# A change to a kernel

A Trainium2 kernel in raw Bass. Each change is traced through the code before it is run; then its result is given, and at the end why.

## The inputs

From the reference program:

~~~python
D_MODEL = 2048
BATCH = 1
SEQ = 256
DEPTH = 1
DEC_BATCH = 8
DEC_SEQ = 4
PAST_LEN = 1024
PAGE_SIZE = 128
HEAD_DIM = 128
N_MIX_HEADS = D_MODEL // HEAD_DIM
MEM_HEADS = 4
FOX_HEADS = (N_MIX_HEADS - MEM_HEADS) // 2
HGRN_HEADS = N_MIX_HEADS - MEM_HEADS - FOX_HEADS
FOX_W = FOX_HEADS * HEAD_DIM
HGRN_W = HGRN_HEADS * HEAD_DIM
MEM_W = MEM_HEADS * HEAD_DIM
MIX_W = FOX_W + HGRN_W + MEM_W
IN_W = 3 * FOX_W + FOX_HEADS + 4 * HGRN_W + MEM_W
MEM_TOKENS = 256
Q_BLOCK = 128
HGRN_CHUNK = 64
N_GROUPS = 4
EXPERTS_PER_GROUP = 8
N_EXPERTS = N_GROUPS * EXPERTS_PER_GROUP
EXPERT_FF = D_MODEL // 4
TOP_K = 2
MOE_BLOCK = 128
EPS = 1e-6
FOX_FORGET_BIAS = 2.0
kernel_name = 'hymba_fox_hgrn2_hier_moe_step'
~~~

The reference program's inputs, by name, type and shape:

~~~text
x_prompt: float32 [1, 256, 2048]
x_sample: float32 [8, 4, 2048]
cache_fox_k: float32 [1, 80, 128, 6, 128]
cache_fox_v: float32 [1, 80, 128, 6, 128]
cache_fox_logf: float32 [1, 80, 128, 6]
cache_mem_k: float32 [1, 8, 256, 4, 128]
cache_mem_v: float32 [1, 8, 256, 4, 128]
state_hgrn: float32 [1, 8, 6, 128, 128]
page_table: int32 [8, 8]
mem_prompt: float32 [1, 256, 2048]
g_attn_norm: float32 [1, 2048]
w_in: float32 [1, 2048, 5894]
b_fox_f: float32 [1, 6]
g_fox_q: float32 [1, 128]
g_fox_k: float32 [1, 128]
lb_logits: float32 [2, 768]
g_hgrn_out: float32 [1, 128]
g_mem_norm: float32 [1, 2048]
w_mem_kv: float32 [1, 2048, 1024]
g_mem_q: float32 [1, 128]
g_mem_k: float32 [1, 128]
w_out: float32 [1, 2048, 2048]
g_ffn_norm: float32 [1, 2048]
w_router_group: float32 [1, 2048, 4]
b_router_group: float32 [1, 4]
w_router_expert: float32 [1, 2048, 32]
b_router_expert: float32 [1, 32]
w_gate_e: float32 [1, 32, 2048, 512]
w_up_e: float32 [1, 32, 2048, 512]
w_down_e: float32 [1, 32, 512, 2048]
~~~

## The kernel

This version passes the check below. Parts that the changes do not touch are left out, as marked.

~~~python
from contextlib import ExitStack
import concourse.bass as bass
from concourse import mybir
D = 2048
P = 128
KC = D // P
SEQ = 256
NB, NL = 8, 4
NS = NB * NL
T = SEQ + NS
TILES = [(0, P), (P, P), (SEQ, NS)]
MEM = 256
HF, HG, HM = 6, 6, 4
FW, MW = HF * P, HM * P
IN_W = 7 * FW + HF + MW
FF_COL = 3 * FW
NPG, PG = 8, 128
POOL = 80
# ... lines 19 to 22 left out
NE, NG, EPG = 32, 4, 8
# ... lines 24 to 28 left out
HQ, HFG, HI, HGT, FQ, FK, FV, MQ = 0, 6, 12, 18, 24, 30, 36, 42
NBLK = 46
NN = HF + HF + HM + HM + HG
SLOTS = 32
XQ = P // SLOTS
QUADS = NE // XQ
GROUPS = 6
FRONT = 4480
# ... lines 37 to 39 left out
def build(nc, x_prompt, x_sample, cache_fox_k, cache_fox_v, cache_fox_logf, cache_mem_k, cache_mem_v,
# ... lines 41 to 47 left out
    ds = bass.ds
# ... lines 49 to 52 left out
    w_out_d = w_out[0].rearrange("(k p) n -> p k n", p=P)
# ... lines 54 to 58 left out
    w_rg_d = w_router_group[0].rearrange("(k p) n -> p k n", p=P)
    w_re_d = w_router_expert[0].rearrange("(k p) n -> p k n", p=P)
# ... lines 61 to 63 left out
    v_pages = cache_fox_v[0].rearrange("g t h d -> g t (h d)")
    ctx = ExitStack()
    with ctx:
# ... lines 67 to 69 left out
        def sem(name):
            return ctx.enter_context(nc.semaphore(name))
        ident = sb("ident", [P, P])
        ones = sb("ones", [P, P])
# ... lines 74 to 85 left out
        one_t = sb("one_t", [P, 1])
        lbw = sb("lbw", [P, 6, HG])
        gq = sb("gq", [P, 5])
        ssq = sb("ssq", [P, 8])
        rstd = sb("rstd", [P, 8])
        b_f = sb("b_f", [HF, 1])
        G_ATT, G_MEM, G_FFN = cols[:, 0:KC], cols[:, KC:2 * KC], cols[:, 2 * KC:3 * KC]
# ... lines 93 to 95 left out
        arena = sb("arena", [P, 45888])
        def view(off, *dims):
            n = 1
            for d in dims:
                n *= d
            a = arena[:, off:off + n]
            if len(dims) == 2:
                return a.rearrange("p (a b) -> p a b", b=dims[1])
            if len(dims) == 3:
                return a.rearrange("p (a b c) -> p a b c", b=dims[1], c=dims[2])
            return a
        RAW = 0
        CAT = RAW + NBLK * T
        MRAW = CAT + KC * T
        MTOK = MRAW + 8 * MEM
        TOK = MTOK + 2 * 1024
        WORK = TOK + 9 * FW
        raw = view(RAW, NBLK, T)
# ... lines 114 to 117 left out
        cat = view(CAT, KC, T)
# ... lines 119 to 121 left out
        ktok, vtok = (view(TOK + n * 3 * FW, 3, FW) for n in range(2))
# ... lines 123 to 135 left out
        front = sb("front", [P, FRONT])
# ... lines 137 to 154 left out
        s_in = [view(MTOK + n * NB * P, NB, P) for n in range(2)]
        ktil = in_front(P, 3, P)
        parity = sb("parity", [P, 2])
# ... lines 158 to 166 stand in the diff
        mk_in = view(MRAW, 2, MW)
# ... lines 168 to 177 stand in the diff
        HSC = TOK + 3 * D
        UNIT5 = HSC + 3 * D
        YT = UNIT5 + UNIT
        FREE = YT + KC * T
# ... lines 182 to 196 left out
        hT = view(FREE, FB, P)
        hS = view(FREE + FB * P, FFW)
# ... lines 199 to 206 stand in the diff
            nonlocal LATE
            n = 1
            for d in dims:
                n *= d
            LATE += n
            assert LATE <= LATE_END
            return view(LATE - n, *dims)
        logits = late(3, NG + NE)
        b_rt = late(NG + NE)[0:1]
# ... lines 216 to 218 left out
        c1g = late(3, NE)
        slot_of = late(3, NE)
        iota1 = late(SLOTS)
# ... lines 222 to 230 stand in the diff
        g_hT = view(HSC, FB, T)
        gbc = view(HSC + FB * T, T)
        gcol = view(FREE, 3, P)
# ... lines 234 to 237 left out
        PARTS = [(t, c) for t in range(3) for c in range(4)]
        LAST_PARTS = [(t, c) for c in range(4) for t in range(3)]
# ... lines 240 to 245 stand in the diff
            t, c, m = HTF[f]
            return PS[:, 4 * (f % 2), :].rearrange("p (c t) -> p c t", c=m)[:, :, 0:TILES[t][1]]
        q_fox = sb("q_fox", [P, HF * 36])
        q_mem = sb("q_mem", [P, HM, 32])
# ... lines 250 to 255 left out
        ptab_row = sb("ptab_row", [1, NB * NPG], i32)
# ... lines 257 to 267 left out
        after_page = sb("after_page", [NB * HF, NPG])
        sq = in_front(P, 2, T)
        hn_r = in_front(P, T)
# ... lines 271 to 276 stand in the diff
        cols_set = sem("cols_set")
        gains_set = sem("gains_set")
# ... lines 279 to 290 left out
        hn_sum = sem("hn_sum")
# ... lines 292 to 311 left out
        out_done = sem("out_done")
# ... lines 313 to 320 stand in the diff
        h_rstd = sem("h_rstd")
        h_scl = sem("h_scl")
        ht_filled = sem("ht_filled")
# ... lines 324 to 330 stand in the diff
        unit_in = [sem(f"unit_in{n}") for n in range(6)]
        group_in = unit_in[0:3]
        moe_prep = sem("moe_prep")
# ... lines 334 to 336 left out
        overflow_set = sem("overflow_set")
# ... lines 338 to 344 stand in the diff
        xg_drained = sem("xg_drained")
# ... lines 346 to 384 left out
        gate_done = sem("gate_done")
# ... lines 386 to 395 left out
        pa_out = sem("pa_out")
# ... lines 397 to 400 left out
        kt_filled = sem("kt_filled")
        kt_act = sem("kt_act")
        kt_dve = sem("kt_dve")
        q_clear = sem("q_clear")
        q_set = sem("q_set")
        d_scored = sem("d_scored")
        v_in, V_IN0 = (v_loaded, s_loaded[0]), (0, 16 * HG // 2)
# ... lines 408 to 413 left out
        d_ot = sem("d_ot")
        d_t = sem("d_t")
        d_tc = sem("d_tc")
        d_pv = sem("d_pv")
        d_out = sem("d_out")
        dve_step = sem("dve_step")
        NORM = [(mem_tok_in[:, 0], P, 3), (mem_tok_in[:, 1], P, 4),
# ... lines 421 to 425 left out
        NORMS = [(raw[:, FQ + h, :], T, 0) for h in range(HF)] + [(raw[:, FK + h, :], T, 1) for h in range(2)] + \
                [(mraw[:, h, :], MEM, 3) for h in range(HM)] + [(raw[:, FK + h, :], T, 1) for h in range(2, HF)]
        NA = len(NORMS)
# ... lines 429 to 432 left out
        SUMS = [range(4 * q, 4 * q + 4) for q in range(4)] + [range(NA, NA + 4), range(NA + 4, NA + 6), range(NB0, NN)]
# ... lines 434 to 436 left out
        SPREAD = [range(4 * q, 4 * q + 4) for q in range(4)] + [range(n, n + 2) for n in (NB0, NB0 + 2, NA, NA + 2, NA + 4)]
# ... lines 438 to 451 stand in the diff
            g, w = 2 * (i // 3), i % 3
# ... lines 453 to 455 left out
        UNITS = [(True, h, qb) for h in range(HF) for qb in range(2)] + \
                [(False, h, qb) for h in range(HM) for qb in range(2)]
        NU = len(UNITS)
# ... lines 459 to 471 left out
        def _(sp):
# ... lines 473 to 514 left out
            no = 0
# ... lines 516 to 522 stand in the diff
                no += 1
            sp.wait_ge(lft_drained, 1)
            sp.dma_start(fox_logf_p[0, 0].rearrange("(a t) h -> t a h", t=P), lftok[:, 0:2, :]).then_inc(out_done, 16)
            sp.dma_start(fox_logf_s[0].rearrange("b l h -> (b l) h"), lftok[0:NS, 2, :]).then_inc(out_done, 16)
            no += 2
            sp.dma_start(ptab_row[:, :], page_table.rearrange("(a b) g -> a (b g)", a=1)).then_inc(ptrow_in, 16)
            sp.wait_ge(ptrow_in, 16)
            def load_key_page(b, g, first=False):
                page = sp.value_load(ptab_row[0:1, ds(b * NPG + g, 1)], min_val=0, max_val=POOL - 1)
                if not first:
                    sp.wait_ge(kt_filled, b * KU + (3 * (g // 2) + 3 - KU))
                sp.dma_start(kpage[g], k_pages[ds(page, 1)].rearrange("g t n -> t (g n)")).then_inc(k_in[g], 16)
            def load_mem_keys(b, first=False):
                if not first:
                    sp.wait_ge(kt_filled, b * KU)
# ... lines 538 to 571 stand in the diff
                             src[ds(p * XQ + x, 1), g % 2].rearrange("e p k n -> p (e k) n")).then_inc(group_in[g % 3], 16)
# ... lines 573 to 580 left out
            def ring_loads(p, last=False):
# ... lines 582 to 592 left out
                if last:
# ... lines 594 to 610 stand in the diff
                for x in (0, 2, 3, 1):
# ... lines 612 to 617 left out
            def expert_loads(e, first=False):
                for c in range(2):
# ... lines 620 to 627 left out
                    for q in range(2):
                        sp.dma_start(wu_u[c][:, 8 * q:8 * q + 8, :],
                                     w_up_r[ds(e, 1), q, :, :, cols].rearrange("e p k n -> p (e k) n")).then_inc(unit_in[2 * c + 1], 16)
                for c in range(2):
# ... lines 632 to 634 left out
                    sp.dma_start(wd_u[c], w_down_d[ds(e, 1), :, :, cols].rearrange("e p k n -> p (e k) n")).then_inc(unit_in[4 + c], 16)
# ... lines 636 to 642 stand in the diff
                sp.wait_ge(part_added, (QUADS + NE) * NPART)
            for n, (t, c) in enumerate(LAST_PARTS):
                w = TILES[t][1]
                sp.wait_ge(part_added, (QUADS - 1) * NPART + n + 1)
                sp.dma_start(y_tok_d[t][:, c * 512:(c + 1) * 512], h_tok[0:w, t, c * 512:(c + 1) * 512]).then_inc(h_out, 16)
            sp.wait_ge(h_out, 16 * NPART)
        @block.gpsimd
        def _(pool):
# ... lines 651 to 719 left out
            states_out(HG - 1)
            pool.wait_ge(stp_out, 16 * HG)
            for n in range(2):
# ... lines 723 to 747 stand in the diff
            act.wait_ge(consts_set, 5)
            act.wait_ge(ssq_clear, 1)
            for group in ((0, 1), (2, 3, 4)):
                for n in group:
                    src, m, c = NORM[n]
# ... lines 753 to 760 left out
                for n in group:
                    src, m, c = NORM[n]
# ... lines 763 to 927 left out
            def key_out(b, i):
                act.wait_ge(kt_filled, b * KU + (i + 1))
                dst = key_unit(i)[1]
# ... lines 931 to 937 left out
            def probs_out(b):
                act.wait_ge(d_t, b + 1)
                act.activation(dprobT[:, 3:5, :], PS[:, 5, 0:MEM].rearrange("p (a r) -> p a r", r=P), ACT.Copy).then_inc(d_tc, 1)
            def outputs_out(b):
                act.wait_ge(d_pv, b + 1)
# ... lines 943 to 948 stand in the diff
                act.wait_ge(d_scored, b + 1)
                for i in range(0, KU, 2):
# ... lines 951 to 953 left out
                        decode_exp(b)
# ... lines 955 to 977 stand in the diff
            def scale_rows(t, w):
                act.activation(by_half(h_scaled[0:w, t, :]), in_halves(h_tok[0:w, t, :]), ACT.Copy,
# ... lines 980 to 1009 left out
        def _(dve):
# ... lines 1011 to 1238 left out
            dve.memset(q_fox[:, :], 0.0).then_inc(q_clear, 1)
            dve.memset(q_mem[:, :, :], 0.0).then_inc(q_clear, 1)
            dve.tensor_copy(same_row.rearrange("p (a r) -> p a r", a=4),
                            strip_sum[:, :].rearrange("p (a r) -> p a r", a=1).to_broadcast([P, 4, 32])).then_inc(q_clear, 1)
            dve.wait_ge(q_clear, 3)
# ... lines 1244 to 1253 stand in the diff
                dve.tensor_copy(dst, PS[:, key_bank(b, i), :].rearrange("p (h t) -> p h t", h=dst.shape[1])).then_inc(kt_dve, 1)
            def decode_max(b):
                dve.wait_ge(d_scored, b + 1)
                dve.tensor_reduce(part_max[:, :], PS[:, 4, 0:256 + NS], AX.X, ALU.max, negate=True).then_inc(d_max, 1)
                dve.tensor_reduce(nmax[:, 3:4], PS[:, 5, 0:MEM], AX.X, ALU.max, negate=True).then_inc(d_max, 1)
# ... lines 1259 to 1287 left out
            for b in range(NB):
# ... lines 1289 to 1291 left out
                for i in range(1, KU, 2):
# ... lines 1293 to 1298 left out
                        if b:
                            heads_out(b - 1)
# ... lines 1301 to 1338 stand in the diff
            el = logits[:, :, NG:NG + NE].rearrange("p t (g e) -> p t g e", g=NG)
            def bc(a, n):
                return a.to_broadcast([P, 3, n])
            first = rw[:, :, 40:48]
            for n in range(EPG):
                ins = dve.memset(first[:, :, n:n + 1], float(EPG - n))
# ... lines 1345 to 1364 left out
            for n, o in enumerate((o1, o2)):
                c = choice[:, :, n, :].rearrange("p t (g e) -> p t g e", g=NG)
                for g in range(NG):
                    ins = dve.tensor_tensor(c[:, :, g, :], o, bc(g1[:, :, g:g + 1], EPG), ALU.mult)
# ... lines 1369 to 1376 left out
            for t, (t0, w) in enumerate(TILES):
                ins = dve.tensor_tensor(slot_of[0:w, t, :], chosen[0:w, t, :], PS[0:w, 5, t * NE:(t + 1) * NE], ALU.mult)
# ... lines 1379 to 1405 left out
            def pair_dve(p, first=False, last=False):
# ... lines 1407 to 1409 left out
                for t in range(3):
                    ins = dve.tensor_tensor(pick_gate[:, t, :, :], pick_tok[:, t, :, :],
# ... lines 1412 to 1443 left out
            n_past = dve.value_load(overflow[0:1, 0:1], min_val=0, max_val=2 * T)
            with dve.If(n_past > 0):
                dve.wait_ge(part_added, QUADS * NPART)
# ... lines 1447 to 1453 stand in the diff
                for n, s in enumerate((hs_done, md_filled)):
                    dve.memset(rw[:, :, n:n + 1], 0.0).then_inc(s, 1)
                with dve.Fori(0, NE) as e:
                    dve.wait_ge(g_filled, e + QUADS)
                    dve.tensor_copy(gcol[:, :, :], over[:, :, ds(e, 1)].to_broadcast([P, 3, P])).then_inc(gcol_set, 1)
# ... lines 1459 to 1472 left out
        def _(pe):
# ... lines 1474 to 1477 left out
            def tokens_transposed(f):
                n, c, m = FILLS[f]
                src, w, _ = NORM[n]
# ... lines 1481 to 1758 left out
            pe.wait_ge(pa_out, NU)
            def key_in(b, i):
                pages = key_unit(i)[0]
                for g in pages:
# ... lines 1763 to 1770 stand in the diff
                    elif pages:
                        src = kpage[pages[a % 2]][:, (4 + a // 2) * P:(5 + a // 2) * P]
                    else:
                        h = 2 * (i - 12) + a // 2
                        src = mk_in[:, a % 2, h * P:(h + 1) * P]
                    last = pe.transpose(PS[:, key_bank(b, i), a * P:(a + 1) * P], src, ident[:, :])
                last.then_inc(kt_filled, 1)
            def strip(j):
                return slice(32 * j, 32 * j + 32)
            def decode_scores(b):
# ... lines 1781 to 1788 left out
                for h in range(HF):
                    for j in range(4):
                        pe.matmul(PS[strip(j), 4, 0:256], q_fox[:, 32 * h:32 * h + 32], keysT[:, h, 256 * j:256 * j + 256],
                                  start=(h == 0), stop=False)
                for j in range(4):
# ... lines 1794 to 1800 stand in the diff
                    pe.matmul(PS[strip(j), 4, 256:256 + NS], rep, no_keys[:, :], start=True, stop=True)
                for j in range(HM):
                    last = pe.matmul(PS[strip(j), 5, 0:MEM], q_mem[:, j, :], mkeysT[:, j, :], start=True, stop=True)
                last.then_inc(d_scored, 1)
# ... lines 1805 to 1820 left out
            def decode_values(b):
                pe.wait_ge(d_tc, b * 2 + 2)
                pe.wait_ge(v_in[b % 2], V_IN0[b % 2] + 128 * (b // 2 + 1))
                pe.wait_ge(mv_loaded, MV0 + 16 * (b + 1))
                if b:
                    pe.wait_ge(d_out, b)
# ... lines 1827 to 1836 stand in the diff
                        last = pe.matmul(PS[strip(j), 7, 256:384], dprobT[:, 3 + a, strip(j)], mv_in[:, a, j * P:(j + 1) * P],
                                         start=(a == 0), stop=(a == 1))
                last.then_inc(d_pv, 1)
            def decode_heads(b):
                pe.wait_ge(d_oc, b + 1)
                pe.wait_ge(d_rcp, b + 1)
                for h in range(HF):
# ... lines 1844 to 1849 stand in the diff
            for b in range(NB):
                for i in range(KU):
# ... lines 1852 to 1855 left out
                    if i == 4:
# ... lines 1857 to 1907 stand in the diff
                o = PS[0:w, 5, t * NE:(t + 1) * NE]
                for a in range(t):
                    pe.matmul(o, ones[:, 0:w], chosen[:, a, :], start=(a == 0), stop=False)
# ... lines 1911 to 1920 left out
            def scatter(p, parts, last_pair=False):
                for n in parts:
# ... lines 1923 to 1930 left out
                    t0, w = TILES[t]
                    pe.matmul(PS[0:w, 2 + n % 4, :], gate_slot[:, t0:t0 + w], yslot[:, c * 512:(c + 1) * 512],
                              start=True, stop=True).then_inc(part_filled, 1)
            def pair_pe(p, first=False, last_pair=False):
# ... lines 1935 to 1969 left out
                for k in range(FB):
                    if last_pair and k >= 2:
                        src = hS[:, k * P:(k + 1) * P]
                    else:
                        src = hS[:, :].rearrange("p (q f k) -> p q k f", q=2, k=2)[:, k // 2, k % 2, :]
# ... lines 1975 to 2017 left out
            n_past = pe.value_load(overflow[0:1, 0:1], min_val=0, max_val=2 * T)
# ... lines 2019 to 2030 stand in the diff
                        last = pe.matmul(PS[:, 6, t0:t0 + w], gcol[0:w, t, :], ident[0:w, 0:w], start=True, stop=True)
# ... lines 2032 to 2045 left out
                    for n, (u, t, c) in enumerate(GPARTS):
# ... lines 2047 to 2049 left out
                        t0, w = TILES[t]
# ... lines 2051 to 2056 left out
N_ROWS_OUT = 8
# ... lines 2058 to 2079 left out
~~~

## The check

Each version is built for the chip and then run in the instruction-level simulator with its race detector on. The run must end, and the outputs must be finite and agree with the reference within bounds. A version can fail by a data race, a semaphore race, a deadlock, NaN or inf, wrong values, a read of memory that it has not written, or a refusal by the build. The simulator fills memory that was never written with NaN and refuses most reads of bytes that still belong to an earlier tile.

## Change 1, to the kernel above

~~~diff
--- before.py
+++ after.py
@@ -158,9 +158,15 @@
         strip_sum = sb("strip_sum", [P, 32])
         probs = view(RAW, 2, SEQ)
         probsT = view(RAW + 2 * SEQ, 2, 2, P)
-        kpage = [view(TOK + (6 + g) * FW, FW) for g in range(3)] + [view(RAW + 1024 + g * FW, FW) for g in range(5)]
-        vpage = [[view(WORK + (4 + g) * FW, FW) for g in range(NPG)],
-                 [view(MTOK + 5 * MEM + g * FW, FW) for g in range(6)] + [view(RAW + FV * T + g * FW, FW) for g in range(2)]]
+        K_EARLY = 5
+        kpage = [view(RAW + 4096, FW), view(RAW + FV * T, FW), view(RAW + FV * T + FW, FW), front[:, 0:FW], front[:, 1504:1504 + FW]] + \
+                [view(RAW + 4096 + g * FW, FW) for g in (1, 2, 3)]
+        VRING = 12
+        vring = [view(WORK + s * FW, FW) for s in range(VRING)]
+        def vpage(b, g):
+            return vring[(NPG * b + g) % VRING]
+        vnew = view(TOK + 8 * FW, FW)
+        qk_new = view(RAW, 16, NS)
         keysT = view(WORK + 12 * FW, HF, PAST)
         dprob = view(WORK + 12 * FW + HF * PAST, 256 + NS)
         same_row = view(WORK + 12 * FW + HF * PAST + 256 + NS, P)
@@ -168,10 +174,10 @@
         mv_in = view(MRAW + 2 * MW, 2, MW)
         mkeysT = view(MRAW + 4 * MW, HM, MEM)
         mprob = view(MRAW + 4 * MW + HM * MEM, MEM)
-        dprobT = view(4864, 5, P)
-        dout = view(4864 + 5 * P, FW + P)
-        wo_slot = [view(o, KC, 256) for o in (RAW, WORK, WORK + 4096)]
-        attnT = view(WORK + 16384, 2, T)
+        dprobT = view(MTOK + 1280, 5, P)
+        dout = view(RAW + MQ * T, FW + P)
+        wo_hgrn = [view(o, HG, 512) for o in (RAW + 1024, RAW + 7168)]
+        wo_rest = [view(o, HF + HM, 512) for o in (RAW + 1024, WORK + 9472, WORK, WORK + 9472)]
         h_tok = view(TOK, 3, D)
         UNIT = 4096
         LATE, LATE_END = 5 * UNIT, TOK
@@ -199,8 +205,8 @@
         pick_tok = view(PICKS, 3, XQ, SLOTS)
         pick_gate = view(PICKS + 3 * P, 3, XQ, SLOTS)
         ahead = view(YT + KC * P, UNIT)
-        w_rt = view(FREE, KC, NG + NE)
-        xgain = view(FREE + KC * (NG + NE), 2, T)
+        w_rt = view(WORK + 14592, KC, NG + NE)
+        hT_blk = [view(WORK + 14592 + KC * (NG + NE) + n * 512, 512) for n in range(2)]
         gate_slot = view(FREE + 2 * FB * P, T)
         g_ffn_r = sb("g_ffn_r", [P, KC])
         def late(*dims):
@@ -222,9 +228,8 @@
         over = late(3, NE)
         chosen = over
         n_over = late(2)
-        lgT = xgain[0:NG + NE, 0, :]
-        ssq_part = late(3, KC)
-        sq_out = late(P)
+        ssq_part = late(3, 4)
+        sq_out = view(WORK + 14592 + KC * (NG + NE) + 1024, 512)
         b_all = late(NG + NE)
         overflow = sb("overflow", [P, 1], i32)
         g_xnT = view(YT, KC, T)
@@ -240,6 +245,9 @@
         GPARTS = [(u, t, c) for u in range(2) for t in range(3) for c in range(2)]
         NPART = len(PARTS)
         assert NPART == len(GPARTS)
+        WO_TILES = [(n, t) for n in range(4) for t in ((0, 1, 2) if n == 0 else (2, 0, 1))]
+        NWO = len(WO_TILES)
+        WO_K = [k for k in range(KC) if not 6 <= k < 12]
         HTF = [(t, c, 4) for t in range(2) for c in range(0, KC, 4)] + [(2, 0, KC)]
         HT_FILLS = len(HTF)
         def ht_out(f):
@@ -271,6 +279,7 @@
         row_of = sb("row_of", [P, 35])
         sq_of = [raw[:, HI + n, :] for n in range(6)] + [sq[:, n, :] for n in range(2)]
         PS = ctx.enter_context(nc.psum_tensor("PS", [P, 8, 512], f32))
+        logits_ps = [PS[:, n, 0:NG + NE] for n in (4, 7, 2)]
         consts_set = sem("consts_set")
         rows_in = sem("rows_in")
         cols_filled = sem("cols_filled")
@@ -313,8 +322,8 @@
         wo_in = [sem(f"wo_in{n}") for n in range(3)]
         x_again = sem("x_again")
         wo_filled = sem("wo_filled")
-        wo_drained = sem("wo_drained")
-        at_filled = sem("at_filled")
+        fill_done = sem("fill_done")
+        fill_added = sem("fill_added")
         h_added = sem("h_added")
         rt_in = sem("rt_in")
         h_ssq = sem("h_ssq")
@@ -324,7 +333,6 @@
         ht_drained = sem("ht_drained")
         lg_filled = sem("lg_filled")
         bias_filled = sem("bias_filled")
-        lgT_set = bias_filled
         rt_sub = sem("rt_sub")
         rt_exp = sem("rt_exp")
         gates_set = sem("gates_set")
@@ -338,7 +346,7 @@
         h_out = sem("h_out")
         ff_filled = sem("ff_filled")
         units_used = sem("units_used")
-        last_in, LAST_IN0 = wo_in + [x_again], (48, 48, 32, 48)
+        last_in, LAST_IN0 = wo_in + [x_again], (64, 64, 64, 48)
         picked_set = sem("picked_set")
         pg_set = sem("pg_set")
         xg_filled = sem("xg_filled")
@@ -438,14 +446,17 @@
         def by_token_fills(dst, b0):
             return [(dst[0:n, t, h0 * P:(h0 + m) * P], n, [raw[:, b0 + h, t0:t0 + n] for h in range(h0, h0 + m)])
                     for t, (t0, n) in enumerate(TILES) for h0, m in ((0, 4), (4, 2))]
+        def values_fills():
+            return [(vnew[0:n, d[0]:d[1]] if n == NS else dst, n, srcs)
+                    for (dst, n, srcs), d in zip(by_token_fills(vtok, FV), [(0, 512), (512, 768)] * 3)]
         def memory_fills(h0):
             return [(mtok[:, t, h0 * P:(h0 + 4) * P], P, [mraw[:, h, t * P:(t + 1) * P] for h in range(h0, h0 + 4)]) for t in range(2)]
-        TOKF = memory_fills(4) + memory_fills(0) + by_token_fills(ktok, FK)[0:2] + by_token_fills(vtok, FV) + by_token_fills(ktok, FK)[2:6]
+        TOKF = memory_fills(4) + memory_fills(0) + by_token_fills(ktok, FK)[0:2] + values_fills() + by_token_fills(ktok, FK)[2:6]
         NTF = len(TOKF)
         TOKB = [6, 7] * 6 + [7] * 4
         KU = 14
         def key_bank(b, i):
-            return (2 * b + i) % 4
+            return i % 2
         def key_unit(i):
             if i >= 12:
                 return [], mkeysT[:, 2 * (i - 12):2 * (i - 12) + 2, :]
@@ -516,7 +527,7 @@
             sp.wait_ge(tk_drained, NTF)
             for dst_p, dst_s, src in ((fox_k_p, fox_k_s, ktok), (fox_v_p, fox_v_s, vtok)):
                 sp.dma_start(dst_p[0, 0].rearrange("(a t) h d -> t a (h d)", t=P), src[:, 0:2, :]).then_inc(out_done, 16)
-                sp.dma_start(dst_s[0].rearrange("b l h d -> (b l) (h d)"), src[0:NS, 2, :]).then_inc(out_done, 16)
+                sp.dma_start(dst_s[0].rearrange("b l h d -> (b l) (h d)"), src[0:NS, 2, :] if src is ktok else vnew[0:NS, :]).then_inc(out_done, 16)
                 no += 2
             for dst, c in ((mem_k_p, 0), (mem_v_p, 512)):
                 sp.dma_start(dst[0, 0].rearrange("(a t) h d -> t a (h d)", t=P), mtok[:, :, c:c + 512]).then_inc(out_done, 16)
@@ -538,34 +549,43 @@
                 sp.dma_start(mk_in, cache_mem_k[0][ds(b, 1)].rearrange("b (a t) h d -> t (b a) (h d)", t=P)).then_inc(mk_loaded, 16)
             sp.wait_ge(blk_filled, 50)
             sp.dma_start(wslot[0][:, :, 0:P], w_in_d[:, :, gt0 + 5 * P:gt0 + 6 * P]).then_inc(w_in_slot[0], 16)
-            for g in range(6):
+            def load_wo_hgrn(n):
+                sp.dma_start(wo_hgrn[n % 2], w_out_d[:, 6:12, n * 512:(n + 1) * 512]).then_inc(wo_in[n % 2], 16)
+            def load_wo_rest(n, landed):
+                sp.dma_start(wo_rest[n][:, 0:HF, :], w_out_d[:, 0:HF, n * 512:(n + 1) * 512]).then_inc(landed, 16)
+                sp.dma_start(wo_rest[n][:, HF:HF + HM, :], w_out_d[:, 12:16, n * 512:(n + 1) * 512]).then_inc(landed, 16)
+            for g in range(K_EARLY):
                 load_key_page(0, g, True)
-            sp.wait_ge(hn_sum, len(SUMS))
-            for g in (6, 7):
-                load_key_page(0, g, True)
+            load_wo_hgrn(0)
             sp.wait_ge(pa_out, NU)
             load_mem_keys(0, True)
-            with sp.Fori(0, NB - 1) as i:
-                for g in range(NPG):
-                    load_key_page(i + 1, g)
-                load_mem_keys(i + 1)
-            sp.wait_ge(kt_filled, NB * KU)
-            sp.dma_start(wo_slot[0], w_out_d[:, :, 0:256]).then_inc(wo_in[0], 16)
-            sp.wait_ge(d_pv, NB)
-            sp.wait_ge(d_ot, NB)
-            for n in (1, 2):
-                sp.dma_start(wo_slot[n], w_out_d[:, :, n * 256:(n + 1) * 256]).then_inc(wo_in[n], 16)
+            sp.wait_ge(gate_done, 2)
+            for g in range(K_EARLY, NPG):
+                load_key_page(0, g, True)
             assert no == N_ROWS_OUT
             sp.wait_ge(out_done, 16 * no)
             for t, (t0, n) in enumerate(TILES):
                 sp.dma_start(h_tok[0:n, t, :], x_tok_d[t]).then_inc(x_again, 16)
-            sp.dma_start(b_rt[:, 0:NG], b_router_group).then_inc(rt_in, 16)
-            sp.dma_start(b_rt[:, NG:NG + NE], b_router_expert).then_inc(rt_in, 16)
-            sp.dma_start(w_rt[:, :, 0:NG], w_rg_d).then_inc(rt_in, 16)
-            sp.dma_start(w_rt[:, :, NG:NG + NE], w_re_d).then_inc(rt_in, 16)
-            for n in range(3, 8):
-                sp.wait_ge(wo_filled, 2 * (n - 2))
-                sp.dma_start(wo_slot[n % 3], w_out_d[:, :, n * 256:(n + 1) * 256]).then_inc(wo_in[n % 3], 16)
+            for g in range(4):
+                load_key_page(1, g)
+            load_wo_hgrn(1)
+            for g in range(4, NPG):
+                load_key_page(1, g)
+            load_mem_keys(1)
+            for b in range(2, NB):
+                for g in range(NPG):
+                    load_key_page(b, g)
+                load_mem_keys(b)
+                if b in (4, 6):
+                    sp.wait_ge(fill_done, b - 2)
+                    load_wo_hgrn(b // 2)
+            sp.wait_ge(kt_filled, NB * KU)
+            sp.wait_ge(fill_done, 6)
+            load_wo_rest(0, wo_in[2])
+            sp.wait_ge(d_scored, NB)
+            load_wo_rest(1, wo_in[0])
+            sp.wait_ge(d_pv, NB)
+            load_wo_rest(2, wo_in[1])
             def load_unit(p, g, x):
                 src = (w_gate_r, w_up_r, w_down_r)[g // 2]
                 sp.dma_start(group_unit(g, x).rearrange("p (k n) -> p k n", n=src.shape[4]),
@@ -594,17 +614,20 @@
                     load_last_columns()
             def load_first(g, x):
                 sp.dma_start(group_unit(g, x).rearrange("p (k n) -> p k n", n=FFW), w_gate_r[x, g]).then_inc(group_in[g % 3], 16)
-            for x in range(2):
-                load_first(0, x)
+            load_first(0, 2)
             load_first(1, 3)
-            sp.wait_ge(wo_filled, 12)
-            load_first(0, 2)
-            sp.wait_ge(wo_filled, 14)
+            sp.wait_ge(d_ot, NB)
+            sp.wait_ge(fill_done, NB)
+            load_first(0, 1)
+            sp.wait_ge(wo_filled, 3)
+            load_first(0, 0)
             load_first(0, 3)
-            sp.wait_ge(h_added, 3 * KC)
+            sp.wait_ge(wo_filled, 6)
+            load_wo_rest(3, wo_in[2])
+            sp.wait_ge(wo_filled, NWO)
             for x in (0, 2):
                 load_first(1, x)
-            sp.wait_ge(lg_filled, KC + 1)
+            sp.wait_ge(lg_filled, NWO)
             sp.dma_start(ahead.rearrange("p (k n) -> p k n", n=FFW), w_gate_r[1, 1]).then_inc(group_in[1], 16)
             sp.wait_ge(units_used, 1)
             for g in range(2, GROUPS):
@@ -636,7 +659,7 @@
             sp.wait_ge(overflow_set, 1)
             n_past = sp.value_load(overflow[0:1, 0:1], min_val=0, max_val=2 * T)
             with sp.If(n_past > 0):
-                sp.wait_ge(ht_filled, KC + HT_FILLS)
+                sp.wait_ge(ht_filled, NWO + HT_FILLS)
                 expert_loads(0, True)
                 with sp.Fori(0, NE - 1) as e:
                     expert_loads(e + 1)
@@ -723,25 +746,30 @@
                 pool.wait_ge(sts_out[n], 16 * HG // 2)
             pool.wait_ge(ptrow_in, 16)
             pool.wait_ge(blk_filled, NFILL)
-            def load_values(b, par):
-                for g in range(NPG):
-                    page = pool.value_load(ptab_row[0:1, ds(b * NPG + g, 1)], min_val=0, max_val=POOL - 1)
-                    pool.dma_start(vpage[par][g], v_pages[ds(page, 1)].rearrange("g t n -> t (g n)")).then_inc(v_in[par], 16)
+            def load_values(b, g):
+                used = NPG * b + g - VRING
+                if used >= 0 and (g == 0 or used % NPG == 0):
+                    pool.wait_ge(d_pv, used // NPG + 1)
+                page = pool.value_load(ptab_row[0:1, ds(b * NPG + g, 1)], min_val=0, max_val=POOL - 1)
+                pool.dma_start(vpage(b, g), v_pages[ds(page, 1)].rearrange("g t n -> t (g n)")).then_inc(v_in[b % 2], 16)
             def load_mem_values(b):
                 pool.dma_start(mv_in, cache_mem_v[0][ds(b, 1)].rearrange("b (a t) h d -> t (b a) (h d)", t=P)).then_inc(mv_loaded, 16)
-            load_values(0, 0)
-            pool.wait_ge(pa_out, NU)
-            load_mem_values(0)
-            pool.wait_ge(out_done, 16 * N_ROWS_OUT)
-            load_values(1, 1)
-            with pool.Fori(0, (NB - 2) // 2) as i:
-                for u in range(2):
-                    pool.wait_ge(d_pv, i * 2 + (u + 1))
-                    load_mem_values(i * 2 + (u + 1))
-                    load_values(i * 2 + (u + 2), u)
-            pool.wait_ge(d_pv, NB - 1)
-            load_mem_values(NB - 1)
-            pool.wait_ge(wo_drained, KC)
+            for b in range(NB):
+                for g in range(NPG):
+                    load_values(b, g)
+                    if g == 3 and b:
+                        pool.wait_ge(d_pv, b)
+                        load_mem_values(b)
+                if b == 0:
+                    pool.wait_ge(pa_out, NU)
+                    load_mem_values(0)
+            pool.wait_ge(d_pv, NB)
+            pool.wait_ge(d_ot, NB)
+            pool.dma_start(b_rt[:, 0:NG], b_router_group).then_inc(rt_in, 16)
+            pool.dma_start(b_rt[:, NG:NG + NE], b_router_expert).then_inc(rt_in, 16)
+            pool.dma_start(w_rt[:, :, 0:NG], w_rg_d).then_inc(rt_in, 16)
+            pool.dma_start(w_rt[:, :, NG:NG + NE], w_re_d).then_inc(rt_in, 16)
+            pool.wait_ge(wo_filled, 9)
             pool.memset(h_scaled[:, 2, :], 0.0).then_inc(consts_set, 1)
         @block.scalar
         def _(act):
@@ -943,6 +971,7 @@
                 if b:
                     act.wait_ge(d_ot, b)
                 act.activation(dout, PS[:, 6:8, :].rearrange("p a b -> p (a b)")[:, 0:FW + P], ACT.Copy).then_inc(d_oc, 1)
+            act.wait_ge(out_done, 16 * N_ROWS_OUT)
             for i in range(0, KU, 2):
                 key_out(0, i)
             for b in range(NB):
@@ -955,23 +984,18 @@
                     if i == 10:
                         probs_out(b)
                 outputs_out(b)
-            def block_squares(n):
-                act.wait_ge(h_added, 3 * n + 3)
-                for t, (t0, w) in enumerate(TILES):
-                    if n or t:
-                        act.wait_ge(h_ssq, 3 * n + t)
-                    act.activation(sq_out[0:w, :], h_tok[0:w, t, n * P:(n + 1) * P], ACT.Square,
-                                   accum_out=ssq_part[0:w, t, n:n + 1]).then_inc(h_ssq, 1)
+            act.activation(ssq[:, 0:1], one_t[:, :], ACT.Sqrt)
             act.wait_ge(moe_prep, 1)
-            for n in range(KC):
-                act.wait_ge(wo_filled, n + 1)
-                if n >= 2:
-                    act.wait_ge(at_filled, n - 1)
-                act.activation(attnT[:, n % 2, :], PS[:, n % 2, 0:T], ACT.Copy).then_inc(wo_drained, 1)
-                if n >= 2:
-                    block_squares(n - 2)
-            block_squares(KC - 2)
-            block_squares(KC - 1)
+            for m, (n, t) in enumerate(WO_TILES):
+                w = TILES[t][1]
+                act.wait_ge(ht_filled, m + 1)
+                if m >= 2:
+                    act.wait_ge(lg_filled, m - 1)
+                act.activation(hT_blk[m % 2][:, 0:4 * w], PS[:, 5 + m % 2, 0:4 * w], ACT.Copy).then_inc(ht_drained, 1)
+                if m:
+                    act.wait_ge(h_ssq, m)
+                act.activation(sq_out[0:w, :], h_tok[0:w, t, n * 512:(n + 1) * 512], ACT.Square,
+                               accum_out=ssq_part[0:w, t, n:n + 1]).then_inc(h_ssq, 1)
             act.wait_ge(h_rstd, 1)
             act.activation(rstd[:, 5:8], ssq[:, 5:8], ACT.Sqrt, bias=eps_t[:, :], scale=1.0 / D).then_inc(h_rstd, 1)
             act.wait_ge(h_rstd, 3)
@@ -1244,10 +1268,26 @@
             dve.wait_ge(hn_done, NN)
             dve.wait_ge(sig_done, 1)
             dve.tensor_tensor(cat[:, 6:6 + HG, :], cat[:, 6:6 + HG, :], raw[:, HGT:HGT + HG, :], ALU.mult).then_inc(gate_done, 1)
+            dve.wait_ge(pa_out, NU)
+            dve.tensor_copy(qk_new[:, 0:2 * HF, :], raw[:, FQ:FQ + 2 * HF, SEQ:T])
+            dve.tensor_copy(qk_new[:, 2 * HF:2 * HF + HM, :], raw[:, MQ:MQ + HM, SEQ:T]).then_inc(gate_done, 1)
+            dve.wait_ge(gate_done, 2)
+            dve.wait_ge(out_done, 16 * N_ROWS_OUT)
             def queries(b):
-                q = slice(SEQ + b * NL, SEQ + (b + 1) * NL)
-                dve.tensor_copy(q_fox[:, :].rearrange("p (h c) -> p h c", c=36)[:, :, 0:NL], raw[:, FQ:FQ + HF, q])
-                dve.tensor_copy(q_mem[:, :, 0:NL], raw[:, MQ:MQ + HM, q]).then_inc(q_set, 1)
+                q = slice(b * NL, (b + 1) * NL)
+                dve.tensor_copy(q_fox[:, :].rearrange("p (h c) -> p h c", c=36)[:, :, 0:NL], qk_new[:, 0:HF, q])
+                dve.tensor_copy(q_mem[:, :, 0:NL], qk_new[:, 2 * HF:2 * HF + HM, q]).then_inc(q_set, 1)
+            def filler_added(b):
+                n, t = divmod(b, 2)
+                o = h_tok[:, t, n * 512:(n + 1) * 512]
+                if b == 0:
+                    dve.wait_ge(x_again, 48)
+                dve.wait_ge(fill_done, b + 1)
+                if t:
+                    for j in range(4):
+                        s = h_tok[0:NS, 2, n * 512 + j * P:n * 512 + (j + 1) * P]
+                        dve.tensor_tensor(s, s, PS[32 * j:32 * j + 32, 3, n * P:(n + 1) * P], ALU.add)
+                dve.tensor_tensor(o, o, PS[:, 2, :], ALU.add).then_inc(fill_added, 1)
             def key_out(b, i):
                 dve.wait_ge(kt_filled, b * KU + (i + 1))
                 dst = key_unit(i)[1]
@@ -1301,38 +1341,34 @@
                     if i == 9:
                         probs_out(b)
                         decode_sums(b)
+                filler_added(b)
             heads_out(NB - 1)
-            def block_gain(n):
-                dve.wait_ge(ht_filled, n + 1)
-                if n >= 2:
-                    dve.wait_ge(lg_filled, n - 1)
-                dve.tensor_scalar(xgain[:, n % 2, :], PS[:, 5 + n % 2, 0:T], G_FFN[:, n:n + 1], None, ALU.mult).then_inc(ht_drained, 1)
             dve.wait_ge(d_ot, NB)
             dve.memset(gates[:, :, :], 0.0)
             step(dve.memset(logits[:, :, :], 0.0))
             dve.memset(ssq_part[:, :, :], 0.0).then_inc(moe_prep, 1)
-            dve.wait_ge(x_again, 48)
-            for n in range(KC):
-                dve.wait_ge(at_filled, n + 1)
-                for t, (t0, w) in enumerate(TILES):
-                    o = h_tok[0:w, t, n * P:(n + 1) * P]
-                    dve.tensor_tensor(o, o, PS[0:w, 2 + n % 2, t * P:(t + 1) * P], ALU.add).then_inc(h_added, 1)
-                if n == 2:
-                    dve.wait_ge(bias_filled, 1)
-                    dve.tensor_copy(b_all, PS[:, 7, 0:NG + NE])
-                if n:
-                    block_gain(n - 1)
-            block_gain(KC - 1)
-            dve.wait_ge(lg_filled, KC)
-            dve.tensor_copy(lgT, PS[0:NG + NE, 4, 0:T]).then_inc(lgT_set, 1)
-            dve.wait_ge(h_ssq, 3 * KC)
+            dve.wait_ge(rt_in, 64)
+            dve.tensor_tensor(w_rt, w_rt, G_FFN.rearrange("p (k a) -> p k a", a=1).to_broadcast([P, KC, NG + NE]), ALU.mult).then_inc(gate_done, 1)
+            dve.wait_ge(bias_filled, 1)
+            dve.tensor_copy(b_all, PS[:, 2, 64:64 + NG + NE])
+            for m, (n, t) in enumerate(WO_TILES):
+                dve.wait_ge(wo_filled, m + 1)
+                if t < 2:
+                    o = h_tok[:, t, n * 512:(n + 1) * 512]
+                    ins = dve.tensor_tensor(o, o, PS[:, t, :], ALU.add)
+                else:
+                    for j in range(4):
+                        o = h_tok[0:NS, 2, n * 512 + j * P:n * 512 + (j + 1) * P]
+                        ins = dve.tensor_tensor(o, o, PS[32 * j:32 * j + 32, 3, n * P:(n + 1) * P], ALU.add)
+                ins.then_inc(h_added, 1)
+            dve.wait_ge(h_ssq, NWO)
             dve.tensor_reduce(ssq[:, 5:8], ssq_part[:, :, :], AX.X, ALU.add).then_inc(h_rstd, 1)
             dve.wait_ge(h_rstd, 2)
             dve.reciprocal(rstd[:, 5:8], rstd[:, 5:8]).then_inc(h_rstd, 1)
             dve.wait_ge(h_rstd, 3)
-            dve.wait_ge(lg_filled, KC + 1)
+            dve.wait_ge(lg_filled, NWO)
             for t, (t0, w) in enumerate(TILES):
-                ins = dve.scalar_tensor_tensor(out=logits[0:w, t, :], in0=PS[0:w, 7, 64 + t * 64:64 + t * 64 + NG + NE],
+                ins = dve.scalar_tensor_tensor(out=logits[0:w, t, :], in0=logits_ps[t][0:w],
                                                scalar=rstd[0:w, 5 + t:6 + t], in1=b_all[0:w, :], op0=ALU.mult, op1=ALU.add)
             step(ins)
             gl = logits[:, :, 0:NG]
@@ -1447,7 +1483,7 @@
                 for f in range(HT_FILLS):
                     t, c, m = HTF[f]
                     t0, w = TILES[t]
-                    dve.wait_ge(ht_filled, KC + f + 1)
+                    dve.wait_ge(ht_filled, NWO + f + 1)
                     dve.tensor_tensor(g_xnT[:, c:c + m, t0:t0 + w], ht_out(f),
                                       g_ffn_r[:, c:c + m].rearrange("p (c a) -> p c a", a=1).to_broadcast([P, m, w]),
                                       ALU.mult).then_inc(ht_drained, 1)
@@ -1763,8 +1799,8 @@
                     pe.wait_ge(k_in[g], b * 16 + (32 if g < 5 else 16))
                 if not pages:
                     pe.wait_ge(mk_loaded, b * 16 + 16)
-                if b or i >= 4:
-                    pe.wait_ge((kt_act, kt_dve)[i % 2], b * (KU // 2) + (i // 2 - 1))
+                if b or i >= 2:
+                    pe.wait_ge((kt_act, kt_dve)[i % 2], b * (KU // 2) + i // 2)
                 for a in range(4):
                     if len(pages) == 1:
                         src = kpage[pages[0]][:, a * P:(a + 1) * P]
@@ -1794,7 +1830,7 @@
                     pe.matmul(PS[strip(j), 4, 0:256], sel_b, decay[:, 256 * j:256 * j + 256], start=False, stop=True)
                 new = PS[strip(0), 4, 256:256 + NS]
                 for h in range(HF):
-                    pe.matmul(new, q_fox[:, 32 * h:32 * h + 32], raw[:, FK + h, SEQ:T], start=(h == 0), stop=False)
+                    pe.matmul(new, q_fox[:, 32 * h:32 * h + 32], qk_new[:, HF + h, :], start=(h == 0), stop=False)
                 pe.matmul(new, sel_b, decay[:, PAST:KEYS], start=False, stop=False)
                 pe.matmul(new, rep, causal4[:, b, :], start=False, stop=True)
                 for j in range(1, 4):
@@ -1827,10 +1863,10 @@
                 for a in range(2):
                     for n, (c, w) in enumerate(((0, 512), (512, 256))):
                         for j in range(4):
-                            pe.matmul(PS[strip(j), 6 + n, 0:w], dprobT[:, a, strip(j)], vpage[b % 2][2 * j + a][:, c:c + w],
+                            pe.matmul(PS[strip(j), 6 + n, 0:w], dprobT[:, a, strip(j)], vpage(b, 2 * j + a)[:, c:c + w],
                                       start=(a == 0), stop=(a == 1 and j // 2 != n))
                 for j, (n, c, w) in enumerate(((0, 0, 256), (0, 256, 256), (1, 512, 128), (1, 640, 128))):
-                    pe.matmul(PS[strip(j), 6 + n, c - 512 * n:c - 512 * n + w], dprobT[0:NS, 2, strip(0)], vtok[0:NS, 2, c:c + w],
+                    pe.matmul(PS[strip(j), 6 + n, c - 512 * n:c - 512 * n + w], dprobT[0:NS, 2, strip(0)], vnew[0:NS, c:c + w],
                               start=False, stop=True)
                 for a in range(2):
                     for j in range(HM):
@@ -1844,6 +1880,65 @@
                     pe.matmul(PS[:, 7, 384 + NL * h:384 + NL * (h + 1)], dout[:, h * P:(h + 1) * P], mix[:, h, :], start=True, stop=True)
                 pe.matmul(PS[:, 7, 384 + NL * HF:384 + NL * (HF + HM)], dout[:, FW:FW + P],
                           mix[:, HF:HF + HM, :].rearrange("p h t -> p (h t)"), start=True, stop=True).then_inc(d_ot, 1)
+            def hgrn_prompt(b, k):
+                n, t = divmod(b, 2)
+                if k == 0:
+                    pe.wait_ge(wo_in[n % 2], 16 * (n // 2 + 1))
+                    if b:
+                        pe.wait_ge(fill_added, b)
+                last = pe.matmul(PS[:, 2, :], cat[:, 6 + k, t * P:(t + 1) * P], wo_hgrn[n % 2][:, k, :], start=(k == 0), stop=(k == HG - 1))
+                if k == HG - 1:
+                    last.then_inc(fill_done, 1)
+            def hgrn_sample(b, k):
+                n = b // 2
+                for j in range(4):
+                    pe.matmul(PS[strip(j), 3, n * P:(n + 1) * P], cat[:, 6 + k, SEQ:T], wo_hgrn[n % 2][:, k, j * P:(j + 1) * P],
+                              start=(k == 0), stop=(k == HG - 1))
+            def filler(b, i):
+                if i % 2 and i < 12:
+                    hgrn_prompt(b, i // 2)
+                if i in (1, 5, 9):
+                    hgrn_sample(b, 3 * (b % 2) + i // 4)
+            WO_IN = [(wo_in[2], 32), (wo_in[0], 64), (wo_in[1], 64), (wo_in[2], 64)]
+            def rest_prompt(n, t, ks):
+                for k in ks:
+                    if t == 0 and k == 0:
+                        pe.wait_ge(*WO_IN[n])
+                    if n and k == 0:
+                        pe.wait_ge(h_added, WO_TILES.index((n - 1, t)) + 1)
+                    last = pe.matmul(PS[:, t, :], cat[:, WO_K[k], t * P:(t + 1) * P], wo_rest[n][:, k, :],
+                                     start=(k == 0), stop=(k == HF + HM - 1))
+                    if k == HF + HM - 1:
+                        last.then_inc(wo_filled, 1)
+            def rest_sample(n):
+                pe.wait_ge(*WO_IN[n])
+                if n:
+                    pe.wait_ge(h_added, WO_TILES.index((n - 1, 2)) + 1)
+                for k in range(HF + HM):
+                    for j in range(4):
+                        last = pe.matmul(PS[strip(j), 3, n * P:(n + 1) * P], cat[:, WO_K[k], SEQ:T], wo_rest[n][:, k, j * P:(j + 1) * P],
+                                         start=(k == 0), stop=(k == HF + HM - 1))
+                last.then_inc(wo_filled, 1)
+            def tile_transposed(m):
+                n, t = WO_TILES[m]
+                w = TILES[t][1]
+                pe.wait_ge(h_added, m + 1)
+                if m >= 2:
+                    pe.wait_ge(ht_drained, m - 1)
+                for c in range(4):
+                    last = pe.transpose(PS[:, 5 + m % 2, c * w:(c + 1) * w], h_tok[0:w, t, n * 512 + c * P:n * 512 + (c + 1) * P], ident[0:w, 0:w])
+                last.then_inc(ht_filled, 1)
+            def tile_logits(m):
+                n, t = WO_TILES[m]
+                w = TILES[t][1]
+                pe.wait_ge(ht_drained, m + 1)
+                if m == 0:
+                    pe.wait_ge(gate_done, 3)
+                for c in range(4):
+                    last = pe.matmul(logits_ps[t][0:w], hT_blk[m % 2][:, c * w:(c + 1) * w], w_rt[:, 4 * n + c, :],
+                                     start=(n == 0 and c == 0), stop=(n == 3 and c == 3))
+                last.then_inc(lg_filled, 1)
+            pe.wait_ge(gate_done, 2)
             for i in range(KU):
                 key_in(0, i)
             decode_scores(0)
@@ -1857,51 +1952,34 @@
                         max_spread(b)
                     if i == 10:
                         probs_in(b)
+                    filler(b, i)
+                    if b + 1 == NB and i < HF + HM:
+                        rest_prompt(0, 0, (i,))
                 decode_values(b)
                 if b + 1 < NB:
                     decode_scores(b + 1)
+                else:
+                    rest_prompt(0, 1, range(HF + HM))
                 decode_heads(b)
-            def by_token(n):
-                pe.wait_ge(wo_drained, n + 1)
-                if n >= 2:
-                    pe.wait_ge(h_added, 3 * (n - 1))
-                for t, (t0, w) in enumerate(TILES):
-                    last = pe.transpose(PS[0:w, 2 + n % 2, t * P:(t + 1) * P], attnT[:, n % 2, t0:t0 + w], ident[:, :])
-                last.then_inc(at_filled, 1)
-            def block_transposed(n):
-                pe.wait_ge(h_added, 3 * n + 3)
-                if n >= 2:
-                    pe.wait_ge(ht_drained, n - 1)
-                for t, (t0, w) in enumerate(TILES):
-                    last = pe.transpose(PS[:, 5 + n % 2, t0:t0 + w], h_tok[0:w, t, n * P:(n + 1) * P], ident[0:w, 0:w])
-                last.then_inc(ht_filled, 1)
-            def block_logits(n):
-                pe.wait_ge(ht_drained, n + 1)
-                last = pe.matmul(PS[0:NG + NE, 4, 0:T], w_rt[:, n, :], xgain[:, n % 2, :], start=(n == 0), stop=(n == KC - 1))
-                last.then_inc(lg_filled, 1)
-            pe.wait_ge(d_out, NB)
-            for n in range(KC + 3):
-                if n < KC:
-                    pe.wait_ge(wo_in[(n // 2) % 3], 16 * (n // 6 + 1))
-                    if n >= 2:
-                        pe.wait_ge(wo_drained, n - 1)
-                    for k in range(KC):
-                        c = (n % 2) * P
-                        last = pe.matmul(PS[:, n % 2, 0:T], wo_slot[(n // 2) % 3][:, k, c:c + P], cat[:, k, :], start=(k == 0), stop=(k == KC - 1))
-                    last.then_inc(wo_filled, 1)
-                if n == 2:
-                    pe.wait_ge(rt_in, 64)
-                    pe.matmul(PS[:, 7, 0:NG + NE], ones[0:1, :], b_rt, start=True, stop=True).then_inc(bias_filled, 1)
-                if 1 <= n <= KC:
-                    by_token(n - 1)
-                if 2 <= n <= KC + 1:
-                    block_transposed(n - 2)
-                if n >= 3:
-                    block_logits(n - 3)
-            pe.wait_ge(lgT_set, 2)
-            for t, (t0, w) in enumerate(TILES):
-                last = pe.transpose(PS[0:w, 7, 64 + t * 64:64 + t * 64 + NG + NE], lgT[:, t0:t0 + w], ident[0:NG + NE, 0:NG + NE])
-            last.then_inc(lg_filled, 1)
+            pe.wait_ge(rt_in, 64)
+            pe.wait_ge(fill_added, NB)
+            pe.matmul(PS[:, 2, 64:64 + NG + NE], ones[0:1, :], b_rt, start=True, stop=True).then_inc(bias_filled, 1)
+            def advance(m):
+                tile_transposed(m)
+                if m:
+                    tile_logits(m - 1)
+            rest_sample(0)
+            advance(0)
+            for n in range(1, 4):
+                rest_sample(n)
+                advance((1, 5, 8)[n - 1])
+                for t in range(2):
+                    rest_prompt(n, t, range(5))
+                    advance(((2, 4), (6, 7), (9, 10))[n - 1][t])
+                    rest_prompt(n, t, range(5, HF + HM))
+                    if (n, t) in ((1, 0), (3, 1)):
+                        advance(3 if n == 1 else 11)
+            tile_logits(NWO - 1)
             pe.wait_ge(moe_prep, 2)
             pe.matmul(PS[:, 5, 128:128 + SLOTS], ones[:, :], tri_le[:, 0:SLOTS], start=True, stop=True)
             for t, (t0, w) in enumerate(TILES):
@@ -2019,12 +2097,12 @@
             with pe.If(n_past > 0):
                 for f, (t, c, m) in enumerate(HTF):
                     if f >= 2:
-                        pe.wait_ge(ht_drained, KC + f - 1)
+                        pe.wait_ge(ht_drained, NWO + f - 1)
                     w = TILES[t][1]
                     for a in range(m):
                         last = pe.transpose(ht_out(f)[:, a, :], h_scaled[0:w, t, (c + a) * P:(c + a + 1) * P], ident[0:w, 0:w])
                     last.then_inc(ht_filled, 1)
-                pe.wait_ge(ht_drained, KC + HT_FILLS)
+                pe.wait_ge(ht_drained, NWO + HT_FILLS)
                 with pe.Fori(0, NE) as e:
                     pe.wait_ge(gcol_set, e + 1)
                     for t, (t0, w) in enumerate(TILES):
~~~

### Trace

1. Inventory, in diff order.
- Views: `kpage`, the 12-slot `vring`, `vnew`, `qk_new`, `dprobT`, `dout`, `wo_hgrn`, `wo_rest`, `w_rt`, `hT_blk`, `ssq_part` and `sq_out` are placed, moved or resized.
- Tables: `WO_TILES` (12), `WO_K`, `logits_ps` in banks 4, 7, 2.
- Semaphores: `fill_done` and `fill_added` come in. `wo_drained`, `at_filled` and `lgT_set` go. `LAST_IN0` changes.
- `key_bank` becomes `i % 2`; sample values go to `vnew`.
- SP: the `hn_sum` wait goes, loads are unrolled, output weights arrive as `wo_hgrn` and `wo_rest`.
- Pool: value ring, router loads, changed wait of the memset.
- ACT: `out_done` wait, new squares and `hT_blk` copies.
- DVE: `qk_new` copies, `filler_added`, gain multiplied into `w_rt`, sums into `h_tok`.
- PE: key waits, fillers, `rest_prompt`, `rest_sample`, per-tile transposes and logits. The old projection loop and its `pe.wait_ge(d_out, NB)` go.

2. Addresses in fp32 columns: CAT=13248, MRAW=17856, MTOK=19904, TOK=21952, WORK=28864, HSC=28096, UNIT5=34240, YT=38336, FREE=42944, arena end 45888. `vring` is 28864..38080 and `keysT` is 38080..44224. `h_tok` is 21952..28096 and `vnew` is 28096..28864, so they touch without overlap. `sq_out` ends at 45568, inside the arena.

3. Key banks. Units i-2 and i share a bank and a draining engine. Before unit i, PE waits for `b * 7 + i // 2`: b=0,i=2 gives 1, b=0,i=13 gives 6, b=1,i=0 gives 7, b=7,i=13 gives 55. Each is exactly the count after the previous occupant was copied out. Two banks suffice.

4. Can the HGRN weight loads deadlock or overwrite? Slot 0 takes n=0 then n=2. SP waits `fill_done` 2 in its b=4 pass, and fillers 0 and 1 are those of n=0. Slot 1 takes n=3 after `fill_done` 4. SP reaches the first load after mem keys 4, which need `kt_filled` 56. Those units are filled ahead of `decode_scores(4)`, so before filler 4 needs `wo_in[0]` at 32. Filler 6 needs `wo_in[1]` at 32, reached likewise. No cycle.

5. Filler accumulation. `hgrn_prompt` runs k=0..5 at i=1,3,..,11 in bank 2. `hgrn_sample` runs k=0,1,2 on even b and 3,4,5 on odd b in bank 3, one open group per strip. The Trainium skill's PSUM page says a starting matmul clears bits over bank × quadrant, not data. A finished earlier n loses only bits. At b=2, `pe.wait_ge(fill_added, b)` sits at k=0 ahead of the sample matmul, so DVE's read of bank 3 is over. `filler_added` pairs SBUF partitions 0..31 with PSUM partitions 32j; the hang rule concerns two SBUF inputs, which this is not.

6. The rest weights. `wo_rest[0]` is 1024..6144, after `kt_filled` 112 and `fill_done` 6. That clears pages 0, 5, 6 and `wo_hgrn[0]`. `wo_rest[1]`, 38336..43456, follows `d_scored` 8. `wo_rest[2]`, 28864..33984, follows `d_pv` 8. `wo_rest[3]` reuses the second range after `wo_filled` 6, when n=1 is complete. The semaphore thresholds agree: `wo_in[2]` 32 then 64, `wo_in[0]` 16+16+32=64, `wo_in[1]` 64. These close.

7. Expert prefetch. `ahead` is 40384..44480, over `wo_rest[3]`, `w_rt` and `hT_blk[0]`. It waits `lg_filled` 12, the last logits matmul. `group_unit` is left out, so the other destinations cannot be fully proved.

8. The removed `hn_sum` wait. `sq_of` still uses `raw[:, HI + n, :]`, columns 3456..5184. The old code put pages 6 and 7 (3328..4864) behind `sp.wait_ge(hn_sum, len(SUMS))`. Now `kpage[0]` (4096..4864) and `wo_hgrn[0]` (1024..4096) load after only `tk_drained`, `lft_drained`, `blk_filled` 50 and `ptrow_in`. Do late norm squares still use those columns? The square-writing lines are left out, so this stays a real but unproved race.

9. The removed `d_out` wait. Who writes the sample columns of `cat` for the last decode batch, and does PE wait? In each step PE's `decode_heads(b)` increments `d_ot`. DVE's `heads_out(b)` then takes the result, and `decode_values(b)` waits `d_out` only to b. The largest such wait is 7, before batch 7's values. The old projection waited `d_out` to NB=8 and then read all of `cat[:, k, :]`.

10. New PE order after `decode_heads(7)`: `pe.wait_ge(rt_in, 64)`, `pe.wait_ge(fill_added, NB)`, the bias matmul, then `rest_sample(0)`. That reads `cat[:, WO_K[k], SEQ:T]` with k covering Fox heads 0..5 and memory heads 12..15, exactly the decode outputs. Its own wait is `wo_in[2]` at 32. Does any of these imply `heads_out(7)`?
 - `fill_added` 8 comes from `filler_added(7)`, which stands before `heads_out(NB - 1)` in DVE's program. It proves nothing about the later instruction.
 - `rt_in` comes from Pool DMAs behind `d_pv` 8 and `d_ot` 8. Both are PE increments, not DVE completion.
 - `wo_in[2]` follows `kt_filled` and `fill_done`, also PE.
 - `bias_filled` goes from PE to DVE, the wrong direction.
 The first later DVE signals are `h_added` in `advance(0)` and `gate_done` 3 in `tile_logits(0)`, both after `rest_sample(0)`.

11. The DMA time behind `rt_in` may let the copy finish first in practice. The skill's overview says engines run independently and synchronise only through semaphores, so that delay is not an order. `rest_prompt(0, ...)` is harmless since it reads prompt columns; the sample read is not. The body of `heads_out` is left out, yet the `d_out` handshake and the need for sample outputs in `cat` identify the write.

12. Remaining places. The Pool memset of `h_scaled[:, 2, :]` (32192..34240) waits `wo_filled` 9, which ends reads of `wo_rest[2]`. `hT_blk` reuse waits `lg_filled` m-1. Transpose banks 5 and 6 wait `ht_drained`. Unrolling raises the number of `value_load` calls; the Trainium skill does not say whether registers limit this.

13. Weighing. The unordered DVE write against the PE read of batch 7's sample columns exists on every schedule. The possible overlap in step 8 is the same kind of fault and would be met earlier. Values would likely be right if timing favours the copy, so a race report is the forecast, ahead of wrong values or a build refusal.

Verdict before the run: it fails with a data race (chance of passing: 12 in 100).

### Result

The version failed with a data race.

~~~text
RaceCondition: Single-core race (core 0)
READ(arena) without proper synchronization with prior op WRITE(arena) which is DVE instruction #836, but this READ is only synchronized with DVE instructions through #835.
Prior Instruction I-4642 : DVE TensorCopy wait:S[d_ot]>=8 out=[dt.float32@arena_set+13532:[[45888, 128], [288, 6], [1, 4]]] in=[dt.float32@PS_set+3968:[[4096, 128], [1, 24]]] 
Current Instruction I-8629 :  PE Matmult wait:S[wo_in2]>=32 out=[dt.float32@PS_set+1536:[[4096, 32], [1, 128]]] in=[dt.float32@arena_set+1024:[[45888, 128], [1, 128]], dt.float32@arena_set+13504:[[45888, 128], [1, 32]]] start_tensor_calc=True stop_tensor_calc=False tile_size=(128, 32) tile_position=(0, 0) 
~~~

## Trying a fix

Steps 9 and 10 name this fault. DVE #836 writes from 13532, which is CAT+256+28, batch 7's Fox columns; PE I-8629 reads 32 columns from 13504 after only `wo_in2` reaches 32. The removed `pe.wait_ge(d_out, NB)` has to return ahead of `rest_sample(0)`.

~~~diff
--- before.py
+++ after.py
@@ -1969,4 +1969,5 @@
                 if m:
                     tile_logits(m - 1)
+            pe.wait_ge(d_out, NB)
             rest_sample(0)
             advance(0)
~~~

`d_out` at 8 follows `heads_out(7)`, so every later sample read of `cat` is ordered after it, memory heads included. No cycle arises: `heads_out(7)` needs `d_ot` 8, which `decode_heads(7)` gives before the wait. Prompt work and fillers stay ahead of it. The risk is a second fault in the parts after this read: expert prefetches into left-out addresses, the squares or the logits banks. The thresholds there recount correctly, so a pass is likelier. Chance of passing: 82 in 100.

The patched version passed the check.

The run confirms that `pe.wait_ge(d_out, NB)` cures the reported race and that no second fault shows in the simulator; the patched version was not run on a chip. No part of the change is given up. "Prompt work and fillers stay ahead of it" holds only for the fillers and the prompt work of n = 0: the `rest_prompt` calls of n = 1 to 3 stand after `rest_sample(0)` and so after the wait. "after only `wo_in2` reaches 32" is loose to the point of false: PE also waits for `rt_in` 64 and `fill_added` 8. That `d_out` covers the memory heads rests on the left-out body of `heads_out`. The printed lines show no other place to mend.

## Why change 1 failed

The deciding rule comes from the Trainium skill's overview page: engines are ordered only through semaphores. In the passing kernel `pe.wait_ge(d_out, NB)` stood ahead of the whole output projection and protected the sample reads of `cat`; the change removed it with the old loop. A chip has the same hole: PE could use stale sample columns. The wait for the router DMAs probably hides it in most runs (not run).

The trace in hindsight. The forecast was right. Steps 9 and 10 decided it, and the message bears out both the pair of instructions and the gap between the engines. One statement is not borne out: step 8 calls the early loads a "real but unproved race", and the runs give no support for "real".

Step 11 rested on the left-out body of `heads_out`; the DVE copy printed in the message now confirms that it writes `cat`. Step 8 rested on left-out norm-square lines. The patched version has the same early loads of `kpage[0]` and `wo_hgrn[0]`, so the checker finds no race there; the chip side stays not run. Step 7's unseen `group_unit` and step 12's `value_load` count are likewise no obstacle to the build or the simulator.

To carry over. When a restructured phase drops a consumer's final wait on a per-iteration semaphore, check that some remaining wait covers the last iteration's write, and check for each signal that is still waited for whether it is ordered after that write: one that the producer gives earlier in its own program, or that another engine gives without waiting for the write, does not cover it.
